# Transformer trunk with state-space scan, sparse attention and two feed-forward layers

A Trainium2 kernel in raw Bass, and a series of changes to it. Each change is traced through the code, then its result is given.

The kernel runs a state-space layer, a feed-forward layer, a sparse-attention layer and a second feed-forward layer over 256 tokens of width 2048, with the residual kept in SBUF. Weights come in units through a ring of four slots: the activation engine rounds each unit into `w_hi`, the vector engine writes the remainder to `w_lo`, and the tensor engine multiplies both against activations that are split the same way. Each output tile fills a PSUM bank with two 256-column halves, of which the activation engine copies one into `cross` and the vector engine adds the two. GpSimd builds masks, sums squares and stages attention operands. Explicit semaphores such as `unit_rounded`, `unit_split`, `unit_used`, `cross_copied` and `tile_out` order the engines, each of which runs its own program.

## The kernel

This version passes the check below. Parts that the changes do not touch are left out, as marked.

~~~python
from contextlib import ExitStack
import numpy as np
import concourse.bass as bass
from concourse import mybir
P = 128
T = 256
L = 128
D_TILES = 2048 // P
RING = 4
UNIT = 8
WARM = 12
EPS = 1e-6
GROUPS = 8
GH = 8
HD = 64
XT_G = 4
HEADS = GROUPS * GH
S_TILES = XT_G * GROUPS
FFN_TILES = 5632 // P
KVG = 4
HPG = 4
NCMP = T // 16 - 1
CMP_L = 32
CMP_N = 2 * KVG * NCMP
KVS_ORDER = [0, 1, 2, 3, 8, 9, 10, 11, 4, 5, 6, 7, 12, 13, 14, 15]
CMP_GAPS = [3, 4, 5, 5, 6, 7, 8, 8, 9, 10, 11, 11, 12, 13, 14, 14]
FOLD_BANK = [2, 6]
NEG = -1e30
FLOOR = -1e20
F32 = mybir.dt.float32
F32R = mybir.dt.float32r
ACT = mybir.ActivationFunctionType
ALU = mybir.AluOpType
AX = mybir.AxisListType
UNITS_OF = {16: [8, 8], 32: [8, 8, 8, 8], 44: [8, 7, 7, 8, 7, 7]}
CONST = {}
# ... lines 37 to 43 left out
N_CONST = _at
# ... lines 45 to 64 left out
    def ends(self, i):
        return {v: k for v, (k, c) in enumerate(self.plan(i)) if c == len(self.cuts) - 1}
# ... lines 67 to 80 left out
    def ends(self, i):
        return {v: k for v, (k, c) in enumerate(self.order) if k is not None and c == 1}
# ... lines 83 to 89 left out
def trunk(nc, x_in, consts_in, head_in, w_ssm_in, w_ssm_out, w_gu0, w_gu1, w_down0, w_down1, w_nsa_in,
# ... lines 91 to 107 left out
    with ctx:
        def sb(name, shape, dt=F32, on=None):
            return (on or ctx).enter_context(nc.sbuf_tensor(name, shape, dt))
        def sem(name):
            return ctx.enter_context(nc.semaphore(name))
# ... lines 113 to 119 left out
        ident = sb("ident", [P, P])
        eps = sb("eps", [P, 2])
        cross = sb("cross", [P, 2, T])
        ssq = sb("ssq", [P, T])
        rstd = sb("rstd", [P, T])
        psq = sb("psq", [P, T])
        def col(name, i=0):
            a = CONST[name] + i
            return cst[:, a:a + 1]
        with ExitStack() as st:
            with ExitStack() as st2:
                xsq = [sb(f"xsq{c}", [P, 4, T], F32, st2) for c in range(4)]
                xg = [sb(f"xg{c}", [P, 4, T], F32, st2) for c in range(4)]
# ... lines 133 to 192 left out
        ps = [ctx.enter_context(nc.psum_tensor(f"ps{i}", [P, 2 * T], F32)) for i in range(8)]
        def bank(p, i, k):
            if p.first_banks and isinstance(i, int) and i == 0:
                return ps[p.first_banks[k]]
            return ps[p.banks[k % len(p.banks)]]
        cum_dram = nc.dram_tensor("cum_scratch", (HEADS, T), F32, kind="Internal").ap()
# ... lines 199 to 208 left out
        resid_step = sem("resid_step")
        xsq_ready, xg_ready = sem("xsq_ready"), sem("xg_ready")
        xy_ready = sem("xy_ready")
        sq_formed, ssq_step = sem("sq_formed"), sem("ssq_step")
        ssum_done, std_ready, rstd_ready = sem("ssum_done"), sem("std_ready"), sem("rstd_ready")
        xn_rounded, xn_ready = sem("xn_rounded"), sem("xn_ready")
        raw_sum = sem("raw_sum")
        out_stored = sem("out_stored")
        dt_abs, dt_exp, dt_step = sem("dt_abs"), sem("dt_exp"), sem("dt_step")
        a_exp, cum_ready, ncum_ready = sem("a_exp"), sem("cum_ready"), sem("ncum_ready")
        wend_ready, cum_stored, tk_formed, tk_ready = sem("wend_ready"), sem("cum_stored"), sem("tk_formed"), sem("tk_ready")
        pad_set, conv_begun, conv_tap, conv_act = sem("pad_set"), sem("conv_begun"), sem("conv_tap"), sem("conv_act")
        z_act = sem("z_act")
# ... lines 222 to 244 left out
        def loop(eng, first, n, body):
            if n > first:
                body(first)
            if n - first == 2:
                body(first + 1)
            elif n - first > 2:
                with eng.Fori(first + 1, n) as i:
                    body(i)
# ... lines 253 to 260 left out
        XN_READY = [4, 4 + D_TILES, 4 + 2 * D_TILES, 4 + 3 * D_TILES]
# ... lines 262 to 264 left out
        EARLY_UNITS, LATE_UNITS = [0, 1, 4, 7], [4, 5, 6, 7]
        def is_body(i, n):
            return isinstance(i, int) and i == n
        OPENING = [(0, 0), (1, 0), (0, 1), (1, 1)]
# ... lines 269 to 277 left out
        def _(sp):
# ... lines 279 to 301 left out
            def store(m):
                sp.wait_ge(tile_out, p.tile0 + 1 + m)
                sp.dma_start(out[:, m], resid[:, m]).then_inc(out_stored, 16)
            loop(sp, 0, D_TILES, store)
            sp.wait_ge(out_stored, 16 * D_TILES)
        @block.scalar
        def _(act):
# ... lines 309 to 311 left out
            def round_unit(c, n, i=0, step=0):
                if not n:
                    return
                w, slot = c + i * step, c % RING
                act.wait_ge(raw_landed[slot], (c // RING + 1) * 16 + i * (step * 16 // RING))
                if c >= RING:
                    act.wait_ge(unit_used, w - RING + 1)
                act.activation(w_hi[:, slot, 0:n * P], raw[:, slot, 0:n * P], ACT.Copy).then_inc(unit_rounded, 1)
            def take_cross(p, i, k, n=T):
                t = p.tile0 + k + i * p.per_body
                end = 2 if p is ph["dt"] else next(v for v, ended in p.ends(i).items() if ended == k)
                act.wait_ge(unit_used, p.unit0 + end + 1 + i * p.body)
                if p.bank_age > 2 or p.first_banks:
                    act.wait_ge(tile_out, t - 1)
                act.activation(cross[:, (p.tile0 + k) % 2, 0:n], bank(p, i, k)[:, n:2 * n], ACT.Copy).then_inc(cross_copied, 1)
            def stream_std(n):
                act.wait_ge(ssum_done, n + 1)
                act.activation(rstd[:], ps[2][:, 0:T], ACT.Sqrt, scale=1.0 / (D_TILES * P), bias=eps[:, 0:1]).then_inc(std_ready, 1)
            for c in range(4):
                act.wait_ge(x_landed[c], 16)
                act.activation(xsq[c][:], resid[:, 4 * c:4 * c + 4], ACT.Square).then_inc(xsq_ready, 1)
            act.dma_start(cst[:, D_TILES:N_CONST], consts_in[:, D_TILES:N_CONST]).then_inc(consts_landed, 16)
            act.dma_start(hc[:], head_in).then_inc(consts_landed, 16)
            for w in range(2):
                round_unit(w, unit_sizes[w])
# ... lines 337 to 339 left out
            for k in range(4):
                act.wait_ge(xy_ready, k + 1)
                act.activation(xn[:, 4 * k:4 * k + 4, 0:T], xy[k][:], ACT.Copy).then_inc(xn_rounded, 1)
            act.wait_ge(consts_landed, 32)
            def dt_body(i, nxt):
                p = ph["dt"]
                round_unit(p.unit0 + RING, nxt[0])
                round_unit(p.unit0 + RING + 1, nxt[1])
                take_cross(p, 0, 0)
                act.activation(hc[:, 1:2], hc[:, 1:2], ACT.Exp).then_inc(a_exp, 1)
                act.wait_ge(tile_out, 1)
                act.activation(wcum[0:HEADS, 1], wcum[0:HEADS, 0], ACT.Abs).then_inc(dt_abs, 1)
                act.wait_ge(dt_abs, 1)
                act.activation(wcum[0:HEADS, 1], wcum[0:HEADS, 1], ACT.Exp, scale=-1.0).then_inc(dt_exp, 1)
# ... lines 354 to 378 left out
            DECAY_HEADS = (range(0, 2), range(2, 5), range(5, 8))
# ... lines 380 to 397 left out
            def ssm_body(g, nxt, scan=True):
                p = ph["ssm"]
                for v in range(p.body):
                    k = v // 2
                    round_unit(p.unit0 + RING + v, nxt[v], g, p.body)
                    if v % 2 == 0 and 1 <= k <= 6:
                        conv_first(p, g, k - 1, k - 1)
                    if v % 2 and v == DECAY_ENDS and scan:
                        scan_decay(g - 1, 2)
                    if v % 2:
                        take_cross(p, g, k)
                        if 1 <= k <= 6:
                            conv_silu(g, k - 1)
                    elif k >= 7:
                        z_silu(g, k - 7)
                    if scan:
                        for at, stage in SCAN_ACT:
                            if at == v:
                                stage(g - 1)
                    elif v == 10:
                        act.wait_ge(cum_ready, 2)
                        act.activation(wcum[0:HEADS, 6], wcum[0:HEADS, 5], ACT.Copy, scale=-1.0).then_inc(ncum_ready, 1)
                        act.activation(wcum[0:HEADS, 7, 0], wcum[0:HEADS, 5, 0], ACT.Exp, scale=-1.0,
                                       bias=wcum[0:HEADS, 5, 0, L - 1:L]).then_inc(wend_ready, 1)
                    elif v == 14:
                        act.wait_ge(tk_formed, 1)
                        act.activation(tk[:], ps[3][:, 0:5 * HEADS].rearrange("p (a h) -> p a h", a=5), ACT.Copy).then_inc(tk_ready, 1)
                z_silu(g, 3)
            DECAY_ENDS = 5
            SCAN_ACT = ((1, scan_sbt), (3, scan_ecum), (3, lambda g: scan_decay(g, 0)), (4, lambda g: scan_decay(g, 1)),
# ... lines 428 to 457 left out
            def ffn(l, p_gu, p_down):
                def body(j, nxt):
                    jj = j + l * FFN_TILES
                    gate_at = 2 if is_body(j, 0) else 1
                    for v in range(4):
# ... lines 463 to 477 left out
                        if v == 3:
                            take_cross(p_gu, j, 1)
                            act.wait_ge(h_formed, jj + 1)
                            act.activation(hid[:, bass.ds(j, 1), 0:T], up[:].rearrange("p (o t) -> p o t", o=1), ACT.Copy).then_inc(hid_rounded, 1)
                bodies(act, p_gu, body)
                out_tiles(p_down, 2 + 2 * l)
            out_tiles(ph["ssm_out"], 1)
            ffn(0, ph["gu0"], ph["down0"])
            def plain_tiles(p, body_extra=None):
                def body(i, nxt):
                    for v in range(p.body):
                        round_unit(p.unit0 + RING + v, nxt[v], i, p.body)
                        if v == 2 and p is ph["kvc"] and is_body(i, 0):
                            stream_std(2)
                        if v in p.ends(i):
                            take_cross(p, i, p.ends(i)[v])
                bodies(act, p, body)
            act.dma_start(w2[:], w_cmp2).then_inc(w2_landed, 16)
            plain_tiles(ph["kvc"])
            plain_tiles(ph["gates"])
            act.wait_ge(tile_out, ph["gates"].tile0 + 1)
            act.activation(gate[:], gate[:], ACT.Exp, scale=-1.0).then_inc(gexp_ready, 1)
            def cin_round(i):
                act.wait_ge(cin_formed, i + 1)
                act.activation(cin[i][:, 0:CMP_L * CMP_N].rearrange("p (l n) -> p l n", l=CMP_L)[:, :, 0:KVG * NCMP],
                               cin_f[i].rearrange("p l g n -> p l (g n)"), ACT.Copy).then_inc(cin_rounded, 1)
            def key_square(n):
                act.wait_ge(cin_ready, 2)
                act.wait_ge(tile_out, ph["kvs"].tile0 + 2 * n + 2)
                act.activation(ksq[n].rearrange("p (a t) -> p a t", a=2), keys[n], ACT.Square).then_inc(ksq_ready, 1)
            def key_std():
                act.wait_ge(kss_done, 1)
                act.activation(krs[:], ps[6][:, 0:4 * KVG], ACT.Sqrt, scale=1.0 / P, bias=eps[:, 0:1]).then_inc(kstd_ready, 1)
            def cmp_copy(i):
                act.wait_ge(unit_used, p.unit0 + p.inner_at[8 * i + 7] + 1)
                act.wait_ge(cin_ready, 2)
                act.activation(halves[i], ps[7][0:CMP_N, 0:T], ACT.Copy).then_inc(cmp_copied, 1)
            def cmp_silu(i):
                act.wait_ge(cmp_folded, i + 1)
                act.activation(chid[:, 2 * i:2 * i + 2], ps[FOLD_BANK[i]][:, 0:CMP_N].rearrange("p (f n) -> p f n", f=2),
                               ACT.Silu).then_inc(chid_ready, 1)
            def values_turned(g):
                act.wait_ge(vt_done, g + 1)
                act.activation(kvt[:, g].rearrange("p a d -> p (a d)"), ps[2 + g][:], ACT.Copy).then_inc(vt_ready, 1)
            p = ph["kvs"]
            steps = {4: lambda: key_square(0), 5: lambda: key_square(1), 8: lambda: key_square(2), 9: lambda: key_square(3),
# ... lines 524 to 552 left out
            def attend(G, v):
                if v == 0:
                    act.wait_ge(qss_done, G + 1)
                    act.wait_ge(exp_done, HPG * G)
                    act.activation(rq[:], ps[6][:, 0:2 * HPG].rearrange("p (c h) -> p c h", c=2), ACT.Sqrt,
                                   bias=eps[:, 1:2]).then_inc(qstd_ready, 1)
                if 3 <= v <= 6:
                    pt0_copy(G, v - 3)
                if 1 <= v <= 4:
                    exps(G, v - 1)
                if v >= 5:
                    o_round(G, v - 5)
                if v == 7:
                    o_round(G, 3)
            def q_body(g):
                p = ph["q"]
                for v in range(p.body):
                    round_unit(p.unit0 + RING + v, UNIT, g, p.body)
                    if v % 2:
                        take_cross(p, g, v // 2)
                    if not is_body(g, 0):
                        attend(g - 1, v)
                    elif v == 0:
                        cmp_silu(1)
                        values_turned(0)
                    elif v == 1:
                        values_turned(1)
                        values_turned(2)
                    elif v == 2:
                        values_turned(3)
                        act.wait_ge(kcmp_done, 1)
                        act.activation(kcsq, ps[6][:, 0:KVG * NCMP], ACT.Square).then_inc(ksq_ready, 1)
                    elif v == 4:
                        act.wait_ge(kss_done, 2)
                        act.activation(krc[:], ps[6][:, P:P + KVG * NCMP], ACT.Sqrt, scale=1.0 / P,
                                       bias=eps[:, 0:1]).then_inc(kstd_ready, 1)
            def last_attend(G, v):
                attend(G, v)
                if v in LATE_UNITS:
                    round_unit(ph["nsa_out"].unit0 + RING + LATE_UNITS.index(v), UNIT)
# ... lines 593 to 596 left out
        def _(pe):
            def gemm_unit(p, i, v, x, n=T):
                k, cut = p.plan(i)[v]
                k0, slot = sum(p.cuts[:cut]), (p.unit0 + v) % RING
                t = p.tile0 + k
                acc = bank(p, i, k)
                before = p.bank_age
                if p.first_banks and is_body(i, 1):
                    pe.wait_ge(tile_out, p.tile0)
                elif cut == 0 and not (p.first_banks and is_body(i, 0)) and (not isinstance(i, int) or t + i * p.per_body >= before):
                    pe.wait_ge(tile_out, t - before + 1 + i * p.per_body)
                pe.wait_ge(unit_split, p.unit0 + v + 1 + i * p.body)
                blocks(acc, x, range(k0, k0 + p.sizes[v]), slot, p.blocks, n)
            def blocks(acc, x, kbs, slot, n_blocks, n=T, quarters=False):
                for b, kb in enumerate(kbs):
                    cols = slice(b * P, (b + 1) * P)
                    if quarters and kb % 4 == 0:
                        pe.wait_ge(xn_ready, kb // 4 + 1)
                    pe.matmul(acc[:, n:2 * n], w_lo[:, slot, cols], x[:, kb, 0:n], start=(kb == 0), stop=False, skip_group_check=True)
                    mm = pe.matmul(acc[:, 0:2 * n], w_hi[:, slot, cols], x[:, kb, 0:2 * n], start=False, stop=(kb == n_blocks - 1),
                                   skip_group_check=True)
                mm.then_inc(unit_used, 1)
            def cmp_unit(p, v, u):
                i, slot = u // 8, (p.unit0 + v) % RING
# ... lines 621 to 625 left out
                for b in range(4):
# ... lines 627 to 630 left out
                    mm = pe.matmul(acc, rows, lo, start=False, stop=(l == CMP_L - 1))
                mm.then_inc(unit_used, 1)
            def cmp_fold(i):
                pe.wait_ge(fold_set, 1)
# ... lines 635 to 644 left out
            def gemm_first(n, p):
                second = [c for k, c in p.plan(0)].index(1)
                for v in range(p.body):
                    if v == 0:
                        pe.wait_ge(xn_ready, XN_READY[n] - D_TILES // 2)
                    if v == second:
                        pe.wait_ge(xn_ready, XN_READY[n])
                    gemm_unit(p, 0, v, xn)
                    if v == second:
                        stream_norm(n)
            def gemm(p, x, first=0, n=T):
                def body(i):
                    for v in range(p.body):
                        gemm_unit(p, i, v, x, n)
                loop(pe, first, p.n, body)
# ... lines 660 to 662 left out
            for c in range(4):
                pe.wait_ge(xsq_ready, c + 1)
                for m in range(4):
                    mm = pe.matmul(ps[2][:, 0:T], ones[:], xsq[c][:, m], start=(c + m == 0), stop=(c + m == 6))
            mm.then_inc(ssum_done, 1)
            for m in range(2 * WARM):
                pe.matmul(ps[3][:, 0:P], ones[:], ones[:], start=True, stop=True)
            for w, (m, c) in enumerate(OPENING):
                p = ph["ssm" if m else "dt"]
                pe.wait_ge(unit_split, w + 1)
                blocks(bank(p, 0, 0), xn, range(8 * c, 8 * c + 8), w, p.blocks, quarters=(m == 0))
            pe.wait_ge(ident_set, 1)
            def turn_dt():
                pe.wait_ge(ncum_ready, 1)
                pe.wait_ge(wend_ready, 1)
                for a, src in enumerate((wcum[0:HEADS, 4, 0], wcum[0:HEADS, 4, 1], wcum[0:HEADS, 6, 0], wcum[0:HEADS, 6, 1],
                                         wcum[0:HEADS, 7, 0])):
                    mm = pe.transpose(ps[3][:, a * HEADS:(a + 1) * HEADS], src, ident[0:HEADS, 0:HEADS])
                mm.then_inc(tk_formed, 1)
            def scan_turn(g):
                pe.wait_ge(conv_act, 6 * g + 6)
# ... lines 684 to 687 left out
                for c in range(2):
# ... lines 689 to 691 left out
                    pe.matmul(ps[4][:, cut], bc[:, 0, cut], bc[:, 1, cut], start=True, stop=True)
                pe.transpose(ps[4][:, 2 * L:3 * L], bc[:, 0, 0:L], ident[:]).then_inc(turned, 1)
            def scan_state(g):
                pe.wait_ge(xw_ready, g + 1)
                pe.wait_ge(sbt_ready, g + 1)
                pe.matmul(ps[4][:], sbt[:, 2 * L:3 * L], xw[:], start=True, stop=True).then_inc(state_done, 1)
            def scan_y(g):
# ... lines 699 to 701 left out
                for h in range(GH):
# ... lines 703 to 706 left out
                    mm = pe.matmul(y[:, L:T], xw[:, xh], cex[:, h], start=False, stop=True)
                mm.then_inc(y_done, 1)
            def scan_sumsq(g):
                pe.wait_ge(sq_summed, g + 1)
                pe.matmul(ps[4][:, 0:T], ones[:], xdt[:, 0, 0:T], start=True, stop=True).then_inc(gss_done, 1)
            p = ph["ssm"]
            SCAN_PE = ((0, scan_turn), (4, scan_state), (9, scan_y), (14, scan_sumsq))
            def ssm_body(g, scan=True):
                for v in range(0 if scan else 2, p.body):
                    gemm_unit(p, g, v, xn)
                    if scan:
                        for at, stage in SCAN_PE:
                            if at == v:
                                stage(g - 1)
                    elif v == 13:
                        turn_dt()
            ssm_body(0, scan=False)
            loop(pe, 1, p.n, ssm_body)
            p = ph["ssm_out"]
            for v in range(p.body):
                if v == 6:
# ... lines 728 to 734 left out
            gemm(p, y_ssm, first=1)
            def spacer(at, x):
                pe.matmul(ps[at][:, 0:T], ones[:], x, start=True, stop=True)
            def ffn(l, p_gu, p_down):
                gemm_first(1 + 2 * l, p_gu)
                for j in (1, 2):
                    for v in range(p_gu.body):
                        gemm_unit(p_gu, j, v, xn)
                spacer(3, ssq[:])
                gemm(p_gu, xn, first=3)
                for v in range(p_down.body):
                    k, c = p_down.plan(0)[v]
                    if k == 0:
                        pe.wait_ge(hid_ready, l * FFN_TILES + sum(p_down.cuts[:c + 1]))
                    gemm_unit(p_down, 0, v, hid)
                gemm(p_down, hid, first=1)
# ... lines 751 to 808 left out
            def scores(G, h):
# ... lines 810 to 815 left out
                mm = pe.matmul(ps[3][:, L:3 * L], q_st[:, h, L:T], kvf[:, bass.ds((G + 16) * T, T)], start=True, stop=True)
                mm.then_inc(scores_done, 1)
            def turn_probs(G, h):
                u = h % 3
# ... lines 820 to 822 left out
                for b in range(2):
                    for a in range(3):
                        pe.transpose(ps[6 + b][:, a * L:(a + 1) * L], prs[u][:, b, a * L:(a + 1) * L], ident[:])
                    mm = pe.transpose(ps[6 + b][0:NCMP, 3 * L:4 * L], prc[:, u, b, 0:NCMP], ident[:])
                mm.then_inc(turned_p, 1)
            def outputs(G, h):
                o, pth = ps[4 + h % 2], pts[h % 2]
                pe.wait_ge(staged, G + 1)
                pe.wait_ge(pt0_ready, G * HPG + (h + 1))
                pe.wait_ge(pt1_ready, G * HPG + (h + 1))
                if not isinstance(G, int) or G * HPG + h >= 2:
                    pe.wait_ge(o_ready, G * HPG + (h - 1))
                for b in range(2):
                    pe.matmul(o[:, 0:T], v_st[:, 2 * b * P:(2 * b + 1) * P], pth[:, b, 0:T], start=(b == 0), stop=False)
                    pe.matmul(o[:, L:T], v_st[:, (2 * b + 1) * P:(2 * b + 2) * P], pth[:, b, T:3 * L], start=False, stop=False)
                pe.matmul(o[:, 0:T].rearrange("p (c l) -> p c l", c=2), vcs[:], pth[0:NCMP, :, 3 * L:4 * L], start=False,
                          stop=True).then_inc(o_done, 1)
            def attend(G, v):
                if 3 <= v <= 6:
                    turn_probs(G, v - 3)
                if v < 4:
                    scores(G, v)
                if v == 0:
                    query_sums(G)
                if v >= 4:
                    outputs(G, v - 4)
            def q_body(g):
                if is_body(g, 1):
                    pe.wait_ge(k_ready, 5)
                for v in range(ph["q"].body):
                    gemm_unit(ph["q"], g, v, xn)
                    if not is_body(g, 0):
                        attend(g - 1, v)
                    elif v == 0:
                        turn_values(1)
                        turn_values(2)
                    elif v == 1:
                        turn_values(3)
                        compressed()
                    elif v == 3:
                        pe.wait_ge(ksq_ready, 5)
                        pe.matmul(ps[6][:, P:P + KVG * NCMP], ones[:], kcsq, start=True, stop=True).then_inc(kss_done, 1)
                    elif v == 5:
                        turn_gates()
            def last_attend(G, v):
                attend(G, v)
                if v == 0:
                    pe.wait_ge(o_ready, UNIT)
                if v == EARLY_UNITS[2]:
                    pe.wait_ge(masked, D_TILES)
                if v in EARLY_UNITS:
                    gemm_unit(ph["nsa_out"], 0, EARLY_UNITS.index(v), o_nsa)
            q_bodies(pe, q_body, last_attend)
            pe.wait_ge(o_ready, D_TILES)
            for v in range(RING, ph["nsa_out"].body):
                gemm_unit(ph["nsa_out"], 0, v, o_nsa)
            spacer(4, kv[:, 16])
            gemm(ph["nsa_out"], o_nsa, first=1)
            ffn(1, ph["gu1"], ph["down1"])
        @block.vector
        def _(dve):
            TT, TS, STT = dve.tensor_tensor, dve.tensor_scalar, dve.scalar_tensor_tensor
            def split_unit(c, n, i=0, step=0):
                if not n:
                    return
                w, slot = c + i * step, c % RING
                dve.wait_ge(unit_rounded, w + 1)
                TT(w_lo[:, slot, 0:n * P], raw[:, slot, 0:n * P], w_hi[:, slot, 0:n * P].bitcast(F32), ALU.subtract).then_inc(unit_split, 1)
            def tile_sum(p, i, k, dst, n=T):
                dve.wait_ge(cross_copied, p.tile0 + k + 1 + i * p.per_body)
                summed = TT(dst, bank(p, i, k)[:, 0:n], cross[:, (p.tile0 + k) % 2, 0:n], ALU.add)
                if p.tile0 in SCALED:
                    summed.then_inc(raw_sum, 1)
                    dve.wait_ge(raw_sum, SCALED[p.tile0] + k + 1 + i * p.per_body)
                    TT(dst, dst, rstd[:] if len(dst.shape) == 2 else rstd[:].unsqueeze(1), ALU.mult).then_inc(tile_out, 1)
                else:
                    summed.then_inc(tile_out, 1)
            def stream_rstd(n):
                dve.wait_ge(std_ready, n + 1)
                dve.reciprocal(rstd[:], rstd[:]).then_inc(rstd_ready, 1)
                dve.wait_ge(rstd_ready, n + 1)
            dve.memset(eps[:, 0:1], EPS)
            dve.memset(eps[:, 1:2], EPS * P).then_inc(eps_set, 1)
            dve.memset(xpad[:, 0:3], 0.0).then_inc(pad_set, 1)
            def scaled(k):
                TT(xy[k][:], xg[k][:], rstd[:].unsqueeze(1).broadcast_to([P, 4, T]), ALU.mult).then_inc(xy_ready, 1)
            def rest(k):
                dve.wait_ge(xn_rounded, k + 1)
                TT(xn[:, 4 * k:4 * k + 4, T:2 * T], xy[k][:], xn[:, 4 * k:4 * k + 4, 0:T].bitcast(F32), ALU.subtract).then_inc(xn_ready, 1)
            dve.wait_ge(gains_landed, 16)
            for c in range(4):
# ... lines 914 to 920 left out
            dve.wait_ge(xg_ready, 4)
            for k in (0, 2):
                scaled(k)
                scaled(k + 1)
                rest(k)
                rest(k + 1)
                split_unit(2 + k // 2, unit_sizes[2 + k // 2])
            dve.wait_ge(consts_landed, 32)
            def dt_body(i, nxt):
                p = ph["dt"]
                split_unit(p.unit0 + RING, nxt[0])
                split_unit(p.unit0 + RING + 1, nxt[1])
                dve.wait_ge(cross_copied, 1)
                STT(h[0], ps[0][0:HEADS, 0:T], hc[:, 0:1], cross[0:HEADS, 0], ALU.add, ALU.add).then_inc(tile_out, 1)
                dve.wait_ge(tile_out, 1)
                TS(h[4], h[0], 0.0, None, ALU.max)
            step = [0]
            h = [wcum[0:HEADS, k].rearrange("p c l -> p (c l)") for k in range(GH)]
            def link(ins):
                step[0] += 1
# ... lines 941 to 1011 left out
            SCAN_DVE = ((1, scan_xdt), (5, scan_w), (10, scan_yz), (15, scan_norm), (17, scan_rest))
            p = ph["ssm"]
            def ssm_body(g, nxt, scan=True):
                for v in range(p.body):
                    k = v // 2
                    taps = v % 2 == 0 and 1 <= k <= 6
                    split_unit(p.unit0 + RING + v, nxt[v], g, p.body)
                    if taps:
                        conv_tap_of(g, k - 1, 2)
                        conv_tap_of(g, k - 1, 1)
                    if v % 2 and k < 6:
                        conv_pad(p, g, k)
                    if scan:
                        for at, stage in SCAN_DVE:
                            if at == v:
                                stage(g - 1)
                    if taps:
                        conv_tap_of(g, k - 1, 0)
                    if not scan:
                        dt_part(v)
                    if v % 2 and k >= 6:
                        if k == 6 and scan:
                            dve.wait_ge(yz_step, 2 * g)
                        tile_sum(p, g, k, sz[:, k - 6])
# ... lines 1036 to 1072 left out
            RESID = {ph[a].tile0: D_TILES * n for n, a in enumerate(("ssm_out", "down0", "nsa_out", "down1"))}
            def ffn(l, p_gu, p_down):
                dve.memset(gpad[:, 0:2], 0.0).then_inc(gpad_set, 1)
                dve.wait_ge(gpad_set, l + 1)
                def body(j, nxt):
                    jj = j + l * FFN_TILES
                    gate_at = 2 if is_body(j, 0) else 1
                    for v in range(4):
# ... lines 1081 to 1093 left out
                        if v == 3:
                            dve.wait_ge(hid_ready, jj)
                            tile_sum(p_gu, j, 1, up[:])
                            dve.wait_ge(tile_out, p_gu.tile0 + 2 + j * 2)
                            dve.wait_ge(gate_act, jj + 1)
                            TT(up[:], up[:], gact[:], ALU.mult).then_inc(h_formed, 1)
                            dve.wait_ge(hid_rounded, jj + 1)
                            row = hid[:, bass.ds(j, 1)].rearrange("p o t -> p (o t)")
                            TT(row[:, T:2 * T], up[:], row[:, 0:T].bitcast(F32), ALU.subtract).then_inc(hid_ready, 1)
                bodies(dve, p_gu, body)
                out_tiles(p_down, 2 + 2 * l)
            out_tiles(ph["ssm_out"], 1)
            ffn(0, ph["gu0"], ph["down0"])
            def plain_tiles(p, dst):
                def body(i, nxt):
                    for v in range(p.body):
                        split_unit(p.unit0 + RING + v, nxt[v], i, p.body)
                        if v == 2 and p is ph["kvc"] and is_body(i, 0):
                            stream_rstd(2)
                        if v in p.ends(i):
                            tile_sum(p, i, p.ends(i)[v], dst(i * p.per_body + p.ends(i)[v]))
                bodies(dve, p, body)
            plain_tiles(ph["kvc"], lambda m: kv[:, bass.ds(m, 1)].rearrange("p o t -> p (o t)"))
            plain_tiles(ph["gates"], lambda m: gate[:])
            TT(kqn[:], col("k_norm"), col("q_norm"), ALU.mult).then_inc(kqn_ready, 1)
            def cin_form(i, g):
                dve.wait_ge(tile_out, ph["kvc"].tile0 + 8)
                for half in range(2):
                    a = CONST["pos"] + 16 * half
                    last = TT(cin_f[i][:, 16 * half:16 * half + 16, g],
                              kv[:, 4 * i + g].rearrange("p (n l) -> p l n", l=16)[:, :, half:half + NCMP],
                              cst[:, a:a + 16].unsqueeze(2).broadcast_to([P, 16, NCMP]), ALU.add)
                if g == KVG - 1:
                    last.then_inc(cin_formed, 1)
            def cin_rest(i):
                n = KVG * NCMP
                both = cin[i][:, 0:CMP_L * CMP_N].rearrange("p (l n) -> p l n", l=CMP_L)
                dve.wait_ge(cin_rounded, i + 1)
                TT(both[:, :, n:2 * n], cin_f[i].rearrange("p l g n -> p l (g n)"), both[:, :, 0:n].bitcast(F32), ALU.subtract).then_inc(cin_ready, 1)
            def norm_keys(n):
                dve.wait_ge(kqn_ready, 1)
                dve.wait_ge(kbc_done, n + 1)
                STT(keys[n], keys[n], kqn[:], ps[2 + n][:].rearrange("p (a t) -> p a t", a=2), ALU.mult, ALU.mult).then_inc(k_ready, 1)
            def key_roots():
                dve.wait_ge(kstd_ready, 1)
                dve.reciprocal(krs[:], krs[:]).then_inc(krs_ready, 1)
                dve.wait_ge(krs_ready, 1)
            def key_diagonals(half):
                a = slice(2 * KVG * half, 2 * KVG * (half + 1))
                TT(kdiag[:, a], ident[:].unsqueeze(1).broadcast_to([P, 2 * KVG, L]), krs[:, a].unsqueeze(2).broadcast_to([P, 2 * KVG, L]),
                   ALU.mult).then_inc(kdiag_ready, 1)
            p = ph["kvs"]
            for v in range(p.body):
                split_unit(p.unit0 + RING + v, UNIT)
                if v in p.ends(0):
                    k = p.ends(0)[v]
                    tile_sum(p, 0, k, kc[:, KVS_ORDER[k], NCMP:] if KVS_ORDER[k] < KVG else kv[:, 8 + KVS_ORDER[k]])
                    if k == 11:
                        key_roots()
                        key_diagonals(0)
                    if k == 12:
                        key_diagonals(1)
                    if k in (13, 14):
                        norm_keys(2 * k - 26)
                        norm_keys(2 * k - 25)
                if v < 8:
                    cin_form(v // 4, v % 4)
                if v in (4, 8):
                    cin_rest(v // 4 - 1)
            def mask(G, h):
                u = h % 3
                dve.wait_ge(scores_done, G * HPG + (h + 1))
                dve.wait_ge(turned_p, G * HPG + h // 3)
                TT(prc[:, u, :, 0:NCMP], ps[2][:, 0:2 * (NCMP + L)].rearrange("p (c n) -> p c n", c=2)[:, :, 0:NCMP], mskc[:], ALU.add).then_inc(cmp_masked, 1)
                for b in range(2):
                    for c, cut in enumerate((slice(0, L), slice(L, 3 * L))):
                        at = cut.start + (0 if b else (c + 1) * NCMP)
                        last = dve.tensor_tensor_reduce(prs[u][:, b, cut], ps[2 + b][:, at:at + (c + 1) * L], msk[:, cut], 1.0, NEG,
                                                        ALU.add, ALU.max, mx[:, h, 2 * b + 2 + c:2 * b + 3 + c])
                last.then_inc(masked, 1)
                dve.wait_ge(cmp_masked, G * HPG + (h + 1))
                dve.tensor_reduce(mx[:, h, 0:2], prc[:, u], AX.X, ALU.max).then_inc(cmp_max, 1)
            def shift(G, h):
                dve.wait_ge(cmp_max, G * HPG + (h + 1))
                dve.wait_ge(masked, G * HPG + (h + 1))
                if h == 0:
                    dve.wait_ge(qstd_ready, G + 1)
                    dve.reciprocal(rq[:], rq[:]).then_inc(rq_step, 1)
                dve.wait_ge(rq_step, G + 1)
                STT(nm[:, h].rearrange("p (b c) -> p b c", b=3), mx[:, h].rearrange("p (b c) -> p b c", b=3), -1.0,
                    rq[:, :, h:h + 1].rearrange("p c o -> p o c").broadcast_to([P, 3, 2]), ALU.mult, ALU.mult).then_inc(nm_ready, 1)
            def normalise(G, h):
                u = h % 3
                H = G * HPG + h
                dve.wait_ge(exp_done, H + 1)
                TS(den[:, h], den[:, h], 1e-30, None, ALU.max).then_inc(den_step, 1)
                dve.wait_ge(den_step, H * 2 + 1)
                dve.reciprocal(den[:, h], den[:, h]).then_inc(den_step, 1)
                dve.wait_ge(den_step, H * 2 + 2)
                TT(cf[:, h].rearrange("p (b c) -> p b c", b=3), den[:, h].rearrange("p (b c) -> p b c", b=3),
                   gate_t[:].rearrange("p c (b h) -> p b c h", b=3)[:, :, :, bass.ds(H, 1)].rearrange("p b c o -> p b (c o)"),
                   ALU.mult).then_inc(cf_ready, 1)
                dve.wait_ge(cf_ready, H + 1)
                by_c = cf[:, h].rearrange("p (b c) -> p b c", b=3)
                TT(prc[:, u, :, 0:NCMP], prc[:, u, :, 0:NCMP], cf[:, h, 0:2].unsqueeze(2).broadcast_to([P, 2, NCMP]), ALU.mult)
                for c, cut in enumerate((slice(0, L), slice(L, 3 * L))):
                    rows = prs[u][:, :, cut]
                    last = TT(rows, rows, by_c[:, 1:3, c:c + 1].broadcast_to([P, 2, (c + 1) * L]), ALU.mult)
                last.then_inc(probs_ready, 1)
            def pt1_copy(G, h):
                dve.wait_ge(turned_p, G * HPG + (h + 1))
                dve.tensor_copy(pts[h % 2][:, 1, 0:3 * L], ps[7][:, 0:3 * L])
                dve.tensor_copy(pts[h % 2][0:NCMP, 1, 3 * L:4 * L], ps[7][0:NCMP, 3 * L:4 * L]).then_inc(pt1_ready, 1)
            def o_rest(G, h):
                dve.wait_ge(o_rounded, G * HPG + (h + 1))
                row = o_nsa[:, bass.ds(G * HPG + h, 1)].rearrange("p o t -> p (o t)")
                TT(row[:, T:2 * T], ps[4 + h % 2][:, 0:T], row[:, 0:T].bitcast(F32), ALU.subtract).then_inc(o_ready, 1)
            def attend_first(G, v):
                if v == 3:
                    pt1_copy(G, 0)
                if v < 4:
                    mask(G, v)
                if 1 <= v <= 3:
                    shift(G, v)
            def attend(G, v):
                if v == 0:
                    shift(G, 0)
                if 4 <= v <= 6:
                    pt1_copy(G, v - 3)
                if 1 <= v <= 4:
                    normalise(G, v - 1)
                if v >= 5:
                    o_rest(G, v - 5)
                if v == 7:
                    o_rest(G, 3)
            def q_body(g):
                p = ph["q"]
                for v in range(p.body):
                    if not is_body(g, 0):
                        attend_first(g - 1, v)
                    split_unit(p.unit0 + RING + v, UNIT, g, p.body)
                    if v % 2:
                        if is_body(g, 0):
                            dve.wait_ge(kbc_done, 4)
                        else:
                            dve.wait_ge(scores_done, (g - 1) * HPG + (v // 2 + 1))
# ... lines 1240 to 1245 left out
                    elif v == 5:
                        dve.wait_ge(kstd_ready, 2)
                        dve.reciprocal(krc[:], krc[:]).then_inc(krs_ready, 1)
                        dve.wait_ge(krs_ready, 2)
                        by_group = [a.rearrange("p (g n) -> p g n", g=KVG) for a in (ps[6][:, 0:KVG * NCMP], krc[:])]
                        STT(kc[:, :, 0:NCMP], by_group[0], kqn[:], by_group[1], ALU.mult, ALU.mult).then_inc(k_ready, 1)
                    elif v == 6:
                        dve.wait_ge(gt_done, 1)
                        TS(gate_t[:].rearrange("p c h -> p (c h)"), ps[7][:, 0:96], 1.0, None, ALU.add).then_inc(gsig_step, 1)
                        dve.wait_ge(gsig_step, 1)
                        dve.reciprocal(gate_t[:], gate_t[:]).then_inc(gt_ready, 1)
                        dve.wait_ge(mask_ready, 1)
                        dve.wait_ge(gt_ready, 1)
                        dve.memset(prc[:], FLOOR).then_inc(floor_set, 1)
                        dve.wait_ge(floor_set, 1)
            def last_attend(G, v):
                attend_first(G, v)
                attend(G, v)
                if v in LATE_UNITS:
                    split_unit(ph["nsa_out"].unit0 + RING + LATE_UNITS.index(v), UNIT)
            q_bodies(dve, q_body, last_attend)
            out_tiles(ph["nsa_out"], 3)
            ffn(1, ph["gu1"], ph["down1"])
        @block.gpsimd
        def _(pool):
            pool.memset(ones[:], 1.0).then_inc(ones_set, 1)
            pool.memset(ident[:], 0.0).then_inc(ident_zero, 1)
            pool.wait_ge(ident_zero, 1)
            pool.affine_select(out=ident[:], in_=ident[:], compare_op=ALU.not_equal, fill=1.0, base=0, pattern=[[-1, P]],
                               channel_multiplier=1).then_inc(ident_set, 1)
            def stream_squares(n, p):
                def ready(m):
                    pool.wait_ge(tile_out, p.tile0 + 1 + m)
                def add(m):
                    ready(m)
                    row = resid[:, bass.ds(m, 1)].rearrange("p o t -> p (o t)")
                    pool.wait_ge(ssq_step, D_TILES * (n - 1) + m)
                    pool.tensor_tensor(psq[:], row, row, ALU.mult).then_inc(sq_formed, 1)
                    pool.wait_ge(sq_formed, (D_TILES - 1) * (n - 1) + m)
                    pool.tensor_tensor(ssq[:], ssq[:], psq[:], ALU.add).then_inc(ssq_step, 1)
                ready(0)
                pool.tensor_tensor(ssq[:], resid[:, 0], resid[:, 0], ALU.mult).then_inc(ssq_step, 1)
# ... lines 1288 to 1309 left out
                def mask(c):
                    return pool.affine_select(out=wcum[:, :, c], in_=wcum[:, :, c], compare_op=ALU.is_ge, fill=NEG, base=0,
                                              pattern=[[0, GH], [1, L]], channel_multiplier=-1)
# ... lines 1313 to 1336 left out
            def stage(G):
                pool.wait_ge(o_done, G * HPG)
                pool.tensor_copy(v_st, kvt[:, bass.ds(G, 1)].rearrange("p o a d -> p (o a d)"))
                pool.tensor_copy(vcs[:], vcn[:, bass.ds(G, 1)].rearrange("p o d -> p (o d)")).then_inc(staged, 1)
# ... lines 1341 to 1359 left out
def padded(w):
    return np.concatenate([w, np.zeros((w.shape[0], P - w.shape[1]), w.dtype)], axis=1)
def columns(v):
    return np.moveaxis(v.reshape(v.shape[:-1] + (-1, P)), -1, 0).reshape(P, -1)
def kernel(**inputs):
# ... lines 1365 to 1408 left out
    args = {k: nc.dram_tensor(k, v.shape, mybir.dt.from_np(v.dtype), kind="ExternalInput").ap() for k, v in arrays.items()}
    out = nc.dram_tensor("out", (P, D_TILES, T), F32, kind="ExternalOutput").ap()
# ... lines 1411 to 1415 left out
~~~

## The check

Each version is built for the chip and then run in the instruction-level simulator with its race detector on. The run must end, and the outputs must be finite and agree with the reference within bounds. A version can fail by a data race (a PSUM bank conflict among them), a semaphore race, a deadlock, NaN or inf, wrong values, a read of memory that it has not written, or a refusal by the build. The simulator fills memory that was never written with NaN and refuses most reads of bytes that still belong to an earlier tile.

## Change 1, to the kernel above

This one passes the check and is taken as given; some later changes start from it.

~~~diff
--- before.py
+++ after.py
@@ -8,7 +8,7 @@
 D_TILES = 2048 // P
 RING = 4
 UNIT = 8
-WARM = 12
+WARM = 16
 EPS = 1e-6
 GROUPS = 8
 GH = 8
~~~

## Change 2, on top of change 1

~~~diff
--- before.py
+++ after.py
@@ -123,6 +123,7 @@
         ssq = sb("ssq", [P, T])
         rstd = sb("rstd", [P, T])
         psq = sb("psq", [P, T])
+        both = cross[0:HD].rearrange("p c t -> p (c t)")
         def col(name, i=0):
             a = CONST[name] + i
             return cst[:, a:a + 1]
@@ -212,7 +213,7 @@
         sq_formed, ssq_step = sem("sq_formed"), sem("ssq_step")
         ssum_done, std_ready, rstd_ready = sem("ssum_done"), sem("std_ready"), sem("rstd_ready")
         xn_rounded, xn_ready = sem("xn_rounded"), sem("xn_ready")
-        raw_sum = sem("raw_sum")
+        raw_sum, halves_joined = sem("raw_sum"), sem("halves_joined")
         out_stored = sem("out_stored")
         dt_abs, dt_exp, dt_step = sem("dt_abs"), sem("dt_exp"), sem("dt_step")
         a_exp, cum_ready, ncum_ready = sem("a_exp"), sem("cum_ready"), sem("ncum_ready")
@@ -321,6 +322,11 @@
                 t = p.tile0 + k + i * p.per_body
                 end = 2 if p is ph["dt"] else next(v for v, ended in p.ends(i).items() if ended == k)
                 act.wait_ge(unit_used, p.unit0 + end + 1 + i * p.body)
+                if p is ph["gates"]:
+                    act.wait_ge(tile_out, t)
+                if p is ph["gates"] or p is ph["dt"]:
+                    act.activation(both, bank(p, i, k)[HD:2 * HD], ACT.Copy).then_inc(cross_copied, 1)
+                    return
                 if p.bank_age > 2 or p.first_banks:
                     act.wait_ge(tile_out, t - 1)
                 act.activation(cross[:, (p.tile0 + k) % 2, 0:n], bank(p, i, k)[:, n:2 * n], ACT.Copy).then_inc(cross_copied, 1)
@@ -496,7 +502,7 @@
             plain_tiles(ph["kvc"])
             plain_tiles(ph["gates"])
             act.wait_ge(tile_out, ph["gates"].tile0 + 1)
-            act.activation(gate[:], gate[:], ACT.Exp, scale=-1.0).then_inc(gexp_ready, 1)
+            act.activation(gate[0:HD], gate[0:HD], ACT.Exp, scale=-1.0).then_inc(gexp_ready, 1)
             def cin_round(i):
                 act.wait_ge(cin_formed, i + 1)
                 act.activation(cin[i][:, 0:CMP_L * CMP_N].rearrange("p (l n) -> p l n", l=CMP_L)[:, :, 0:KVG * NCMP],
@@ -606,12 +612,23 @@
                 elif cut == 0 and not (p.first_banks and is_body(i, 0)) and (not isinstance(i, int) or t + i * p.per_body >= before):
                     pe.wait_ge(tile_out, t - before + 1 + i * p.per_body)
                 pe.wait_ge(unit_split, p.unit0 + v + 1 + i * p.body)
+                if p is ph["gates"]:
+                    narrow_blocks(acc, x, range(k0, k0 + p.sizes[v]), slot, p.blocks)
+                    return
                 blocks(acc, x, range(k0, k0 + p.sizes[v]), slot, p.blocks, n)
-            def blocks(acc, x, kbs, slot, n_blocks, n=T, quarters=False):
+            def narrow_blocks(acc, x, kbs, slot, n_blocks, quarters=False):
+                for b in range(0, len(kbs), 2):
+                    pair = [(kbs[b + s], acc[0:HD], slice((b + s) * P, (b + s) * P + HD)) for s in range(2)]
+                    if quarters and kbs[b] % 4 == 0:
+                        pe.wait_ge(xn_ready, kbs[b] // 4 + 1)
+                    for kb, half, cols in pair:
+                        pe.matmul(half[:, T:2 * T], w_lo[:, slot, cols], x[:, kb, 0:T], start=(kb < 2), stop=False, skip_group_check=True)
+                    for kb, half, cols in pair:
+                        mm = pe.matmul(half, w_hi[:, slot, cols], x[:, kb], start=False, stop=(kb >= n_blocks - 2), skip_group_check=True)
+                mm.then_inc(unit_used, 1)
+            def blocks(acc, x, kbs, slot, n_blocks, n=T):
                 for b, kb in enumerate(kbs):
                     cols = slice(b * P, (b + 1) * P)
-                    if quarters and kb % 4 == 0:
-                        pe.wait_ge(xn_ready, kb // 4 + 1)
                     pe.matmul(acc[:, n:2 * n], w_lo[:, slot, cols], x[:, kb, 0:n], start=(kb == 0), stop=False, skip_group_check=True)
                     mm = pe.matmul(acc[:, 0:2 * n], w_hi[:, slot, cols], x[:, kb, 0:2 * n], start=False, stop=(kb == n_blocks - 1),
                                    skip_group_check=True)
@@ -670,7 +687,10 @@
             for w, (m, c) in enumerate(OPENING):
                 p = ph["ssm" if m else "dt"]
                 pe.wait_ge(unit_split, w + 1)
-                blocks(bank(p, 0, 0), xn, range(8 * c, 8 * c + 8), w, p.blocks, quarters=(m == 0))
+                if m == 0:
+                    narrow_blocks(bank(p, 0, 0), xn, range(8 * c, 8 * c + 8), w, p.blocks, quarters=True)
+                else:
+                    blocks(bank(p, 0, 0), xn, range(8 * c, 8 * c + 8), w, p.blocks)
             pe.wait_ge(ident_set, 1)
             def turn_dt():
                 pe.wait_ge(ncum_ready, 1)
@@ -888,7 +908,17 @@
                 w, slot = c + i * step, c % RING
                 dve.wait_ge(unit_rounded, w + 1)
                 TT(w_lo[:, slot, 0:n * P], raw[:, slot, 0:n * P], w_hi[:, slot, 0:n * P].bitcast(F32), ALU.subtract).then_inc(unit_split, 1)
+            def join_halves(p, done):
+                dve.wait_ge(cross_copied, p.tile0 + 1)
+                TT(both, bank(p, 0, 0)[0:HD], both, ALU.add).then_inc(halves_joined, 1)
+                dve.wait_ge(halves_joined, done + 1)
             def tile_sum(p, i, k, dst, n=T):
+                if p is ph["gates"]:
+                    join_halves(p, 1)
+                    TT(gate[0:HD], cross[0:HD, 0], cross[0:HD, 1], ALU.add).then_inc(raw_sum, 1)
+                    dve.wait_ge(raw_sum, SCALED[p.tile0] + 1)
+                    TT(gate[0:HD], gate[0:HD], rstd[0:HD], ALU.mult).then_inc(tile_out, 1)
+                    return
                 dve.wait_ge(cross_copied, p.tile0 + k + 1 + i * p.per_body)
                 summed = TT(dst, bank(p, i, k)[:, 0:n], cross[:, (p.tile0 + k) % 2, 0:n], ALU.add)
                 if p.tile0 in SCALED:
@@ -930,8 +960,8 @@
                 p = ph["dt"]
                 split_unit(p.unit0 + RING, nxt[0])
                 split_unit(p.unit0 + RING + 1, nxt[1])
-                dve.wait_ge(cross_copied, 1)
-                STT(h[0], ps[0][0:HEADS, 0:T], hc[:, 0:1], cross[0:HEADS, 0], ALU.add, ALU.add).then_inc(tile_out, 1)
+                join_halves(p, 0)
+                STT(h[0], cross[0:HD, 0], hc[:, 0:1], cross[0:HD, 1], ALU.add, ALU.add).then_inc(tile_out, 1)
                 dve.wait_ge(tile_out, 1)
                 TS(h[4], h[0], 0.0, None, ALU.max)
             step = [0]
~~~

The `dt` and `gates` tiles use 64-column weights through `narrow_blocks`, `take_cross` copies partitions `HD:2 * HD` of their bank into `both`, and `join_halves` adds partitions `0:HD`. Two things are to be checked: whether each `start=(kb < 2)` matmul leaves the other block's partial sum in `half` intact, and whether partitions `HD:2 * HD` of the bank hold this tile's sums when `take_cross` reads them.

In `narrow_blocks` both entries of `pair` take `acc[0:HD]` as `half`. For `kb` 0 and then `kb` 1 a `start=True` matmul writes `half[:, T:2 * T]`. The Trainium skill's PSUM page says that a first matmul clears the written bits of the bank and overwrites its output, so block 1 replaces block 0's `w_lo` product. That term is lost silently; this write, made with `skip_group_check=True`, stops nothing, so the run goes on.

The bank of the `dt` tile is `ps[0]`, as the removed line with `ps[0][0:HEADS, 0:T]` shows. Opening units 0 and 2 are its two halves, and every matmul in them writes partitions 0 to 63. The square sums went to `ps[2]` and the warm-up matmuls to `ps[3]`. `take_cross` waits for `unit_used` to reach 3, so both halves are complete, and then copies `bank(p, i, k)[HD:2 * HD]`, partitions 64 to 127.

Those partitions hold no sum of this tile: they were never written. The read breaks there, in the first `take_cross` of the kernel, ahead of `join_halves`. A chip would add stale PSUM contents to `dt`.

Verdict: it reads memory that it has not written, or goes out of bounds.

Result: the version read memory that it had not written, or went out of bounds.

~~~text
RuntimeError: Attempt to read data for psum tensor ps0 (id: 1) accessed memory that's uninitialized
~~~

## Change 3, on top of change 1

~~~diff
--- before.py
+++ after.py
@@ -718,7 +718,7 @@
                         for at, stage in SCAN_PE:
                             if at == v:
                                 stage(g - 1)
-                    elif v == 13:
+                    elif v == 12:
                         turn_dt()
             ssm_body(0, scan=False)
             loop(pe, 1, p.n, ssm_body)
@@ -876,7 +876,7 @@
             pe.wait_ge(o_ready, D_TILES)
             for v in range(RING, ph["nsa_out"].body):
                 gemm_unit(ph["nsa_out"], 0, v, o_nsa)
-            spacer(4, kv[:, 16])
+            spacer(4, kv[:, 8])
             gemm(ph["nsa_out"], o_nsa, first=1)
             ffn(1, ph["gu1"], ph["down1"])
         @block.vector
@@ -924,7 +924,8 @@
                 scaled(k + 1)
                 rest(k)
                 rest(k + 1)
-                split_unit(2 + k // 2, unit_sizes[2 + k // 2])
+            for w in range(2, RING):
+                split_unit(w, unit_sizes[w])
             dve.wait_ge(consts_landed, 32)
             def dt_body(i, nxt):
                 p = ph["dt"]
@@ -1116,6 +1117,10 @@
             plain_tiles(ph["kvc"], lambda m: kv[:, bass.ds(m, 1)].rearrange("p o t -> p (o t)"))
             plain_tiles(ph["gates"], lambda m: gate[:])
             TT(kqn[:], col("k_norm"), col("q_norm"), ALU.mult).then_inc(kqn_ready, 1)
+            dve.wait_ge(gexp_ready, 1)
+            TS(gate[:], gate[:], 1.0, None, ALU.add).then_inc(gsig_step, 1)
+            dve.wait_ge(gsig_step, 1)
+            dve.reciprocal(gate[:], gate[:]).then_inc(gsig_step, 1)
             def cin_form(i, g):
                 dve.wait_ge(tile_out, ph["kvc"].tile0 + 8)
                 for half in range(2):
@@ -1173,7 +1178,6 @@
                 last.then_inc(masked, 1)
                 dve.wait_ge(cmp_masked, G * HPG + (h + 1))
                 dve.tensor_reduce(mx[:, h, 0:2], prc[:, u], AX.X, ALU.max).then_inc(cmp_max, 1)
-            def shift(G, h):
                 dve.wait_ge(cmp_max, G * HPG + (h + 1))
                 dve.wait_ge(masked, G * HPG + (h + 1))
                 if h == 0:
@@ -1208,18 +1212,11 @@
                 dve.wait_ge(o_rounded, G * HPG + (h + 1))
                 row = o_nsa[:, bass.ds(G * HPG + h, 1)].rearrange("p o t -> p (o t)")
                 TT(row[:, T:2 * T], ps[4 + h % 2][:, 0:T], row[:, 0:T].bitcast(F32), ALU.subtract).then_inc(o_ready, 1)
-            def attend_first(G, v):
-                if v == 3:
-                    pt1_copy(G, 0)
+            def attend(G, v):
+                if 3 <= v <= 6:
+                    pt1_copy(G, v - 3)
                 if v < 4:
                     mask(G, v)
-                if 1 <= v <= 3:
-                    shift(G, v)
-            def attend(G, v):
-                if v == 0:
-                    shift(G, 0)
-                if 4 <= v <= 6:
-                    pt1_copy(G, v - 3)
                 if 1 <= v <= 4:
                     normalise(G, v - 1)
                 if v >= 5:
@@ -1229,8 +1226,6 @@
             def q_body(g):
                 p = ph["q"]
                 for v in range(p.body):
-                    if not is_body(g, 0):
-                        attend_first(g - 1, v)
                     split_unit(p.unit0 + RING + v, UNIT, g, p.body)
                     if v % 2:
                         if is_body(g, 0):
@@ -1259,7 +1254,6 @@
                         dve.memset(prc[:], FLOOR).then_inc(floor_set, 1)
                         dve.wait_ge(floor_set, 1)
             def last_attend(G, v):
-                attend_first(G, v)
                 attend(G, v)
                 if v in LATE_UNITS:
                     split_unit(ph["nsa_out"].unit0 + RING + LATE_UNITS.index(v), UNIT)
~~~

Gate sigmoid steps on `gate` are added after the `gates` tile, `shift` is folded into `mask`, the attention steps run in one `attend`, `turn_dt` and two unit splits move, and `spacer` reads `kv[:, 8]`. Two things are to be checked: whether `gate_t` ends as the sigmoid of the gate sums with every `gsig_step` wait matching its step, and whether `kv[:, 8]` is written before `spacer` reads it.

The added lines raise `gsig_step` twice: the `TS` on `gate` brings it to 1 and the reciprocal of `gate` to 2. Both run before the `kvs` loop. In `q_body` at `v == 6` the vector engine then issues `TS(gate_t[:]...)`, whose increment is the third, followed by `dve.wait_ge(gsig_step, 1)` and `dve.reciprocal(gate_t[:], gate_t[:])`.

That wait asks for 1 while the count already stands at 2, so it passes without the `TS` on `gate_t` having finished. The reciprocal reads `gate_t` with nothing ordering it behind the write. The Trainium skill's VectorE page states that the pipeline drain does not make a read after a write on the same engine safe, so a chip can read stale columns as well. The sigmoid steps also occur twice on the way to `gate_t`; that is a wrong value, seen only when outputs are compared, after the race.

`spacer(4, kv[:, 8])` stands behind `pe.wait_ge(o_ready, D_TILES)`. The sixteen `o_rest` steps that raise `o_ready` follow the gate step in the vector queue, so the race comes first whatever `kv[:, 8]` holds.

Verdict: it fails with a data race.

Result: the version failed with a data race.

~~~text
RaceCondition: Single-core race (core 0)
READ(gate_t) without proper synchronization with prior op WRITE(gate_t) which is DVE instruction #1498, but this READ is only synchronized with DVE instructions through #1495.
Prior Instruction I-12689 : DVE TensorScalarPtr wait:S[gt_done]>=1 out=[dt.float32@gate_t_set:[[96, 128], [1, 96]]] in=[dt.float32@ps7_set:[[512, 128], [1, 96]], 1] op0=AluOpType.add reverse0=False op1=AluOpType.bypass reverse1=False apply_transpose=False is_tensor_scalar_addr=False is_scalar_tensor_tensor=False is_tensor_tensor_scan=False negate_second_output=False  update:S[gsig_step]++1
Current Instruction I-12691 : DVE Reciprocal wait:S[gsig_step]>=1 out=[dt.float32@gate_t_set:[[96, 128], [1, 96]]] in=[dt.float32@gate_t_set:[[96, 128], [1, 96]]]  update:S[gt_ready]++1
  F
~~~

## Change 4, on top of change 1

~~~diff
--- before.py
+++ after.py
@@ -718,7 +718,7 @@
                         for at, stage in SCAN_PE:
                             if at == v:
                                 stage(g - 1)
-                    elif v == 13:
+                    elif v == 12:
                         turn_dt()
             ssm_body(0, scan=False)
             loop(pe, 1, p.n, ssm_body)
@@ -1133,26 +1133,18 @@
             def norm_keys(n):
                 dve.wait_ge(kqn_ready, 1)
                 dve.wait_ge(kbc_done, n + 1)
-                STT(keys[n], keys[n], kqn[:], ps[2 + n][:].rearrange("p (a t) -> p a t", a=2), ALU.mult, ALU.mult).then_inc(k_ready, 1)
+                STT(keys[n], keys[n], kqn[:], ps[2 + n][:], ALU.mult, ALU.mult).then_inc(k_ready, 1)
             def key_roots():
                 dve.wait_ge(kstd_ready, 1)
                 dve.reciprocal(krs[:], krs[:]).then_inc(krs_ready, 1)
-                dve.wait_ge(krs_ready, 1)
-            def key_diagonals(half):
-                a = slice(2 * KVG * half, 2 * KVG * (half + 1))
-                TT(kdiag[:, a], ident[:].unsqueeze(1).broadcast_to([P, 2 * KVG, L]), krs[:, a].unsqueeze(2).broadcast_to([P, 2 * KVG, L]),
-                   ALU.mult).then_inc(kdiag_ready, 1)
             p = ph["kvs"]
             for v in range(p.body):
                 split_unit(p.unit0 + RING + v, UNIT)
                 if v in p.ends(0):
                     k = p.ends(0)[v]
-                    tile_sum(p, 0, k, kc[:, KVS_ORDER[k], NCMP:] if KVS_ORDER[k] < KVG else kv[:, 8 + KVS_ORDER[k]])
+                    tile_sum(p, 0, k, kv[:, 8 + KVS_ORDER[k]])
                     if k == 11:
                         key_roots()
-                        key_diagonals(0)
-                    if k == 12:
-                        key_diagonals(1)
                     if k in (13, 14):
                         norm_keys(2 * k - 26)
                         norm_keys(2 * k - 25)
@@ -1173,7 +1165,6 @@
                 last.then_inc(masked, 1)
                 dve.wait_ge(cmp_masked, G * HPG + (h + 1))
                 dve.tensor_reduce(mx[:, h, 0:2], prc[:, u], AX.X, ALU.max).then_inc(cmp_max, 1)
-            def shift(G, h):
                 dve.wait_ge(cmp_max, G * HPG + (h + 1))
                 dve.wait_ge(masked, G * HPG + (h + 1))
                 if h == 0:
@@ -1208,18 +1199,11 @@
                 dve.wait_ge(o_rounded, G * HPG + (h + 1))
                 row = o_nsa[:, bass.ds(G * HPG + h, 1)].rearrange("p o t -> p (o t)")
                 TT(row[:, T:2 * T], ps[4 + h % 2][:, 0:T], row[:, 0:T].bitcast(F32), ALU.subtract).then_inc(o_ready, 1)
-            def attend_first(G, v):
-                if v == 3:
-                    pt1_copy(G, 0)
+            def attend(G, v):
+                if 3 <= v <= 6:
+                    pt1_copy(G, v - 3)
                 if v < 4:
                     mask(G, v)
-                if 1 <= v <= 3:
-                    shift(G, v)
-            def attend(G, v):
-                if v == 0:
-                    shift(G, 0)
-                if 4 <= v <= 6:
-                    pt1_copy(G, v - 3)
                 if 1 <= v <= 4:
                     normalise(G, v - 1)
                 if v >= 5:
@@ -1229,8 +1213,6 @@
             def q_body(g):
                 p = ph["q"]
                 for v in range(p.body):
-                    if not is_body(g, 0):
-                        attend_first(g - 1, v)
                     split_unit(p.unit0 + RING + v, UNIT, g, p.body)
                     if v % 2:
                         if is_body(g, 0):
@@ -1259,7 +1241,6 @@
                         dve.memset(prc[:], FLOOR).then_inc(floor_set, 1)
                         dve.wait_ge(floor_set, 1)
             def last_attend(G, v):
-                attend_first(G, v)
                 attend(G, v)
                 if v in LATE_UNITS:
                     split_unit(ph["nsa_out"].unit0 + RING + LATE_UNITS.index(v), UNIT)
~~~

The vector engine drops `key_diagonals`, sums every `kvs` tile into `kv`, uses `ps[2 + n][:]` in `norm_keys` unreshaped, folds `shift` into `mask`, and `turn_dt` moves to `v == 12`. Two things are to be checked: whether every reader of `kdiag` and every wait on `kdiag_ready` is still served, and whether `keys[n]` and `kc` match the summed tiles in place and `ps[2 + n][:]` in shape.

`key_diagonals` raised `kdiag_ready` once at `k == 11` and once at `k == 12`. Both calls are removed, so these two increments and the data they announced are missing. That is a fault for a reader of `kdiag`, but its place lies past the twelfth tile of `kvs`.

`tile_sum` formerly sent orders 0 to 3 to `kc[:, KVS_ORDER[k], NCMP:]`; now they go to `kv[:, 8]` to `kv[:, 11]`. `keys` is not edited. `key_square(0)` waits for `cin_ready` 2 and for `tile_out` at `ph["kvs"].tile0 + 2`, which are tiles 0 and 1, and squares `keys[0]`. In the version it starts from, those two tiles lay in rows 0 and 1 of `kc`. The `STT` on `kc` in `q_body` fills only `0:NCMP` and comes later, and `norm_keys(0)` comes at `k == 13`. In `norm_keys`, `ps[2 + n][:]` still has 512 elements, two times `T`.

So the first read of `keys[0]` takes bytes of `kc` that this version has not written, and the read is refused before tile 11. A chip would square old contents as keys.

Verdict: it reads memory that it has not written, or goes out of bounds.

Result: the version read memory that it had not written, or went out of bounds.

~~~text
RuntimeError: Attempt to read data for sbuf tensor kc (id: 61) accessed memory that's potentially conflicting with
  - hid (line 110, 
~~~

## Change 5, to the kernel above

~~~diff
--- before.py
+++ after.py
@@ -718,7 +718,7 @@
                         for at, stage in SCAN_PE:
                             if at == v:
                                 stage(g - 1)
-                    elif v == 13:
+                    elif v == 12:
                         turn_dt()
             ssm_body(0, scan=False)
             loop(pe, 1, p.n, ssm_body)
~~~

In the first `ssm` body the tensor engine calls `turn_dt` after unit 12 instead of after unit 13. Two things are to be checked: whether `ncum_ready` and `wend_ready` can both be raised without any tensor-engine work that now follows `turn_dt`, and whether `ps[3][:, 0:5 * HEADS]` holds no live tile from the earlier transposes until the copy into `tk`.

In the first `ssm` body `turn_dt` waits on `ncum_ready` and `wend_ready`, which the activation engine raises at `v == 10` after `cum_ready` reaches 2. By then `round_unit` has asked for `unit_used` only through unit 10, and the last `take_cross` was for unit 9. The work now behind `turn_dt` begins with unit 13. Its result leaves through `take_cross` at `v == 13`, and its slot is reused by the `round_unit` at `v == 13`. Both stand after the `cum_ready` wait in the activation engine's stream, so neither can be needed for it. The two semaphores rise, and unit 13 follows.

The transposes fill columns 0 to 319 of `ps[3]`. The call moves across one `gemm_unit`, which adds to the bank of tile 6 that unit 12 opened. At its former place `turn_dt` ran with tile 6 complete and its `take_cross` still ahead, with no wait for it, and that kernel passes; tile 6 therefore lies in another bank. Unit 13 is a second cut and waits only on `unit_split`, so no bank wait is skipped. That wait frees no earlier tile either: the vector engine issues `conv_pad` for tile 3 ahead of the split of unit 12, and `conv_pad` for tile 4 behind the split of unit 13. `tk_formed` guards the copy into `tk` at `v == 14`.

Verdict: it passes the check.

Result: the version passed the check.

## Change 6, on top of change 1

~~~diff
--- before.py
+++ after.py
@@ -123,6 +123,7 @@
         ssq = sb("ssq", [P, T])
         rstd = sb("rstd", [P, T])
         psq = sb("psq", [P, T])
+        both = cross[0:HD].rearrange("p c t -> p (c t)")
         def col(name, i=0):
             a = CONST[name] + i
             return cst[:, a:a + 1]
@@ -212,7 +213,7 @@
         sq_formed, ssq_step = sem("sq_formed"), sem("ssq_step")
         ssum_done, std_ready, rstd_ready = sem("ssum_done"), sem("std_ready"), sem("rstd_ready")
         xn_rounded, xn_ready = sem("xn_rounded"), sem("xn_ready")
-        raw_sum = sem("raw_sum")
+        raw_sum, halves_joined = sem("raw_sum"), sem("halves_joined")
         out_stored = sem("out_stored")
         dt_abs, dt_exp, dt_step = sem("dt_abs"), sem("dt_exp"), sem("dt_step")
         a_exp, cum_ready, ncum_ready = sem("a_exp"), sem("cum_ready"), sem("ncum_ready")
@@ -496,7 +497,7 @@
             plain_tiles(ph["kvc"])
             plain_tiles(ph["gates"])
             act.wait_ge(tile_out, ph["gates"].tile0 + 1)
-            act.activation(gate[:], gate[:], ACT.Exp, scale=-1.0).then_inc(gexp_ready, 1)
+            act.activation(gate[0:HD], gate[0:HD], ACT.Exp, scale=-1.0).then_inc(gexp_ready, 1)
             def cin_round(i):
                 act.wait_ge(cin_formed, i + 1)
                 act.activation(cin[i][:, 0:CMP_L * CMP_N].rearrange("p (l n) -> p l n", l=CMP_L)[:, :, 0:KVG * NCMP],
@@ -606,12 +607,23 @@
                 elif cut == 0 and not (p.first_banks and is_body(i, 0)) and (not isinstance(i, int) or t + i * p.per_body >= before):
                     pe.wait_ge(tile_out, t - before + 1 + i * p.per_body)
                 pe.wait_ge(unit_split, p.unit0 + v + 1 + i * p.body)
+                if p is ph["gates"]:
+                    narrow_blocks(acc, x, range(k0, k0 + p.sizes[v]), slot, p.blocks)
+                    return
                 blocks(acc, x, range(k0, k0 + p.sizes[v]), slot, p.blocks, n)
-            def blocks(acc, x, kbs, slot, n_blocks, n=T, quarters=False):
+            def narrow_blocks(acc, x, kbs, slot, n_blocks, quarters=False):
+                for b in range(0, len(kbs), 2):
+                    pair = [(kbs[b + s], acc[0:HD], slice((b + s) * P, (b + s) * P + HD)) for s in range(2)]
+                    if quarters and kbs[b] % 4 == 0:
+                        pe.wait_ge(xn_ready, kbs[b] // 4 + 1)
+                    for kb, half, cols in pair:
+                        pe.matmul(half[:, T:2 * T], w_lo[:, slot, cols], x[:, kb, 0:T], start=(kb < 2), stop=False, skip_group_check=True)
+                    for kb, half, cols in pair:
+                        mm = pe.matmul(half, w_hi[:, slot, cols], x[:, kb], start=False, stop=(kb >= n_blocks - 2), skip_group_check=True)
+                mm.then_inc(unit_used, 1)
+            def blocks(acc, x, kbs, slot, n_blocks, n=T):
                 for b, kb in enumerate(kbs):
                     cols = slice(b * P, (b + 1) * P)
-                    if quarters and kb % 4 == 0:
-                        pe.wait_ge(xn_ready, kb // 4 + 1)
                     pe.matmul(acc[:, n:2 * n], w_lo[:, slot, cols], x[:, kb, 0:n], start=(kb == 0), stop=False, skip_group_check=True)
                     mm = pe.matmul(acc[:, 0:2 * n], w_hi[:, slot, cols], x[:, kb, 0:2 * n], start=False, stop=(kb == n_blocks - 1),
                                    skip_group_check=True)
@@ -670,7 +682,10 @@
             for w, (m, c) in enumerate(OPENING):
                 p = ph["ssm" if m else "dt"]
                 pe.wait_ge(unit_split, w + 1)
-                blocks(bank(p, 0, 0), xn, range(8 * c, 8 * c + 8), w, p.blocks, quarters=(m == 0))
+                if m == 0:
+                    narrow_blocks(bank(p, 0, 0), xn, range(8 * c, 8 * c + 8), w, p.blocks, quarters=True)
+                else:
+                    blocks(bank(p, 0, 0), xn, range(8 * c, 8 * c + 8), w, p.blocks)
             pe.wait_ge(ident_set, 1)
             def turn_dt():
                 pe.wait_ge(ncum_ready, 1)
@@ -888,7 +903,17 @@
                 w, slot = c + i * step, c % RING
                 dve.wait_ge(unit_rounded, w + 1)
                 TT(w_lo[:, slot, 0:n * P], raw[:, slot, 0:n * P], w_hi[:, slot, 0:n * P].bitcast(F32), ALU.subtract).then_inc(unit_split, 1)
+            def join_halves(p, done):
+                dve.wait_ge(cross_copied, p.tile0 + 1)
+                TT(both, bank(p, 0, 0)[0:HD], both, ALU.add).then_inc(halves_joined, 1)
+                dve.wait_ge(halves_joined, done + 1)
             def tile_sum(p, i, k, dst, n=T):
+                if p is ph["gates"]:
+                    join_halves(p, 1)
+                    TT(gate[0:HD], cross[0:HD, 0], cross[0:HD, 1], ALU.add).then_inc(raw_sum, 1)
+                    dve.wait_ge(raw_sum, SCALED[p.tile0] + 1)
+                    TT(gate[0:HD], gate[0:HD], rstd[0:HD], ALU.mult).then_inc(tile_out, 1)
+                    return
                 dve.wait_ge(cross_copied, p.tile0 + k + 1 + i * p.per_body)
                 summed = TT(dst, bank(p, i, k)[:, 0:n], cross[:, (p.tile0 + k) % 2, 0:n], ALU.add)
                 if p.tile0 in SCALED:
@@ -930,8 +955,8 @@
                 p = ph["dt"]
                 split_unit(p.unit0 + RING, nxt[0])
                 split_unit(p.unit0 + RING + 1, nxt[1])
-                dve.wait_ge(cross_copied, 1)
-                STT(h[0], ps[0][0:HEADS, 0:T], hc[:, 0:1], cross[0:HEADS, 0], ALU.add, ALU.add).then_inc(tile_out, 1)
+                join_halves(p, 0)
+                STT(h[0], cross[0:HD, 0], hc[:, 0:1], cross[0:HD, 1], ALU.add, ALU.add).then_inc(tile_out, 1)
                 dve.wait_ge(tile_out, 1)
                 TS(h[4], h[0], 0.0, None, ALU.max)
             step = [0]
~~~

The `dt` and `gates` tiles use 64-column weights through `narrow_blocks`, and `join_halves` adds partitions `0:HD` of their bank to `both`, a view of the two `cross` slots, while `take_cross` stays as it was. Two things are to be checked: whether both slots of `cross[0:HD]` hold the terms `join_halves` must add, and whether each `start=(kb < 2)` matmul leaves the other block's partial sum in `half` intact.

For `dt`, `take_cross` copies `bank(p, i, k)[:, n:2 * n]` with `n=T` into `cross[:, (p.tile0 + k) % 2, 0:n]`: columns 256 to 511 of all 128 partitions, into one slot. The bank is `ps[0]`, as the replaced `STT` line shows. `narrow_blocks` writes `acc[0:HD]` for both entries of `pair`, so opening units 0 and 2 fill partitions 0 to 63 only. The copy waits for `unit_used` 3 and then reads 64 written partitions and 64 never written ones, and breaks there.

The rows above 63 are not used by `join_halves`, so on a chip that copy alone would do no harm. The join itself would: `both` spans two slots, one copy fills one of them, and the other is added without this tile's data.

In place two, `kb` 0 and `kb` 1 both use `start=True` on the same `half[:, T:2 * T]`. The second overwrites the first, and block 0's `w_lo` product is lost. That is silent, and `join_halves` waits on `cross_copied`, so the activation engine's read is met first.

Verdict: it reads memory that it has not written, or goes out of bounds.

Result: the version read memory that it had not written, or went out of bounds.

~~~text
RuntimeError: Attempt to read data for psum tensor ps0 (id: 1) accessed memory that's partially uninitialized
~~~
